# A change to a kernel

A Trainium2 kernel in raw Bass. Each change is traced through the code before it is run; then its result is given, and at the end why.

## The inputs

From the reference program:

~~~python
D_MODEL = 1024
BATCH = 1
SEQ = 512
DEPTH = 2
CHUNK = 64
N_A = DEPTH // 2
N_B = DEPTH - N_A
CONV_WIDTH = 3
N_HEADS = 16
HEAD_DIM = D_MODEL // N_HEADS
D_FF = -(-8 * D_MODEL // (3 * 256)) * 256
Q_BLOCK = 128
N_MOD = 6
LN_EPS = 1e-5
DEEPNORM_ALPHA = (2.0 * DEPTH) ** 0.25
DEEPNORM_BETA = (8.0 * DEPTH) ** -0.25
DEPTH_2 = 1
MLA_HEADS = 4
QK_NOPE = 128
QK_ROPE = 64
V_HEAD = 128
Q_LORA = 256
KV_LORA = 256
QK_HEAD = QK_NOPE + QK_ROPE
MLA_WIDTH = MLA_HEADS * V_HEAD
HG_HEADS = 4
HG_DK = 128
HG_DV = 128
HG_FDIM = HG_HEADS * HG_DK
HG_WIDTH = HG_HEADS * HG_DV
D_MIX = MLA_WIDTH + HG_WIDTH
D_FF_2 = -(-8 * D_MODEL // (3 * 256)) * 256
PLE_DIM = 256
ROPE_THETA = 10000.0
EPS = 1e-6
IN_SIZES = (Q_LORA, KV_LORA, QK_ROPE, HG_FDIM, HG_FDIM, HG_FDIM, HG_WIDTH, HG_WIDTH)
D_IN = sum(IN_SIZES)
IN_SPLITS = tuple(int(v) for v in np.cumsum(IN_SIZES)[:-1])
_drawn_inputs = setup_inputs
def setup_inputs(seed=0):
    out = dict(first_inputs(seed))
    for name, value in second_inputs(seed + 1).items():
        if name != "x":
            out[name + "_2"] = value
    return out
def setup_inputs(seed=0):
    import zlib
    import numpy as np
    out = dict(_drawn_inputs(seed))
    spreads = {}
    factors = {'b_ada': 3.555,
     'b_ada_kv': 8.0,
     'w_k': 3.313,
     'w_f': 8.0,
     'b_f': 4.729,
     'attn_w_q': 3.316,
     'g_qa_2': 8.0,
     'g_kva_2': 8.0,
     'g_qn_2': 8.0,
     'g_kn_2': 8.0,
     'lb_param_2': 64.0,
     'g_ple_2': 200.0,
     'g_hgo_2': 8.0,
     'g_ffn_2': 7.414,
     'p_2': 3.195,
     'w_ple_gate_2': 4.554,
     'w_ple_proj_2': 3.2}
    for name, (base, spread) in spreads.items():
        noise = np.random.default_rng([zlib.crc32(name.encode()), seed]).standard_normal(out[name].shape)
        drawn = base * np.exp(spread * noise) if base else spread * noise
        out[name] = __import__('jax').numpy.asarray(drawn.astype(out[name].dtype))
    for name, factor in factors.items():
        out[name] = (out[name] * factor).astype(out[name].dtype)
    return out
~~~

## The kernel

This version passes the check below. Parts that the changes do not touch are left out, as marked.

~~~python
from contextlib import ExitStack
import numpy as np
import concourse.bass as bass
from concourse import mybir
F32 = mybir.dt.float32
F32R = mybir.dt.float32r
I32 = mybir.dt.int32
ALU = mybir.AluOpType
ACT = mybir.ActivationFunctionType
AX = mybir.AxisListType
P = 128
S = 512
D = 1024
DT = D // P
TT = S // P
F = 2816
FT = F // P
FFN_PARTS = ((0, 12), (12, 10))
ALPHA = 4.0 ** 0.25
LN_EPS, RMS_EPS = 1e-5, 1e-6
FOX_HEADS, FOX_DIM = 16, 64
MLA_HEADS, NOPE, ROPE, VH = 4, 128, 64, 128
QK_HEAD = NOPE + ROPE
HG_HEADS, CHUNK = 4, 64
NCH = S // CHUNK
MASKED = -1e30
COL = 256
SLOT = 2048
GS = 1024
C_IDENT, C_ONES, C_MEAN, C_MASK, C_TRIF, C_TRIB, C_ROT, C_RESET, C_FREQ = 0, 128, 256, 384, 512, 576, 640, 704, 1216
C_COLS = 1217
# ... lines 32 to 58 left out
class Queue:
    def __init__(self, sem):
        self.sem, self.items, self.count = sem, [], 0
    def do(self, emit, *after):
        self.count += 1
        self.items.append((emit, list(flat(after)), self.sem, 1))
        return (self.sem, self.count)
    def quiet(self, emit, *after):
        self.items.append((emit, list(flat(after)), None, 0))
    def dma(self, out, in_, sem, *after):
        self.items.append((lambda e: e.dma_start(out, in_), list(flat(after)), sem, 16))
# ... lines 70 to 73 left out
        for emit, after, sem, by in self.items:
# ... lines 75 to 86 left out
    def mm(self, out, w, x, start, stop, *after, signal=False, shared=False):
        put = self.do if signal else self.quiet
        return put(lambda e: e.matmul(out, w, x, start=start, stop=stop, skip_group_check=shared), *after)
    def turn(self, out, x, ident, *after, signal=False):
        put = self.do if signal else self.quiet
        return put(lambda e: e.transpose(out, x, ident), *after)
class VecQueue(Queue):
    def tt(self, out, a, b, op, *after):
        return self.do(lambda e: e.tensor_tensor(out, a, b, op), *after)
    def ts(self, out, a, s1, op0, s2, op1, *after):
        if op1 is None:
            return self.do(lambda e: e.tensor_scalar(out, a, s1, None, op0), *after)
        return self.do(lambda e: e.tensor_scalar(out, a, s1, s2, op0, op1), *after)
    def stt(self, out, a, s, b, op0, op1, *after):
        return self.do(lambda e: e.scalar_tensor_tensor(out=out, in0=a, scalar=s, in1=b, op0=op0, op1=op1), *after)
    def copy(self, out, a, *after):
        return self.do(lambda e: e.tensor_copy(out, a), *after)
# ... lines 104 to 106 left out
    def act(self, out, a, func, *after, scale=1.0, bias=0.0, accum=None):
        return self.do(lambda e: e.activation(out, a, func, bias=bias, scale=scale, accum_out=accum), *after)
class Buf:
    def __init__(self, ap, home=None, start=0):
        self.ap, self.home, self.start, self.ready, self.free = ap, home, start, [], []
    @property
    def old(self):
        return self.ready + self.free
    def wrote(self, *marks):
        self.ready, self.free = list(marks), []
    def read(self, *marks):
        self.free += marks
class Ring:
    def __init__(self, bufs):
        self.bufs, self.n = bufs, 0
    def next(self):
        self.n += 1
        return self.bufs[(self.n - 1) % len(self.bufs)]
# ... lines 125 to 129 left out
def wide(ap):
    return ap.unsqueeze(2).to_broadcast((P, NCH, CHUNK))
def take_over(new, old):
    for a, b in zip(new, old):
        a.ready, a.free = [], list(b.old)
def program(nc, t, out):
    with ExitStack() as ctx:
        sem = lambda name: ctx.enter_context(nc.semaphore(name))
# ... lines 138 to 141 left out
        def at(name, cols, dt, offset=None):
            if offset is None:
                offset = place[0]
                place[0] += (cols * 4 + 63) // 64 * 64
            h = nc.alloc_sbuf_tensor_at(name, [P, cols], dt, offset=offset)
            return h, offset
        def tiles(h, n):
            return [Buf(h[:, i * S:(i + 1) * S], h, i * S) for i in range(n)]
        w_raw = [at(f"w_raw{i}", SLOT, F32)[0] for i in range(3)]
        w_hi = [at(f"w_hi{i}", SLOT, F32R)[0] for i in range(2)]
        w_lo = [at(f"w_lo{i}", SLOT, F32R)[0] for i in range(2)]
        X = tiles(at("stream", DT * S, F32)[0], DT)
# ... lines 154 to 156 left out
        A = tiles(at("operand_scratch", 2 * DT * S, F32, off)[0], 2 * DT)
        gh, off = at("hidden_hi", 12 * S, F32R)
        gl, off2 = at("hidden_lo", 12 * S, F32R)
        G_hi, G_lo = tiles(gh, 12), tiles(gl, 12)
        G = tiles(at("hidden_scratch", 24 * S, F32, off)[0], 24)
        eh, off = at("scratch", 22 * S, F32)
        E = tiles(eh, 22)
        m_raw = [Buf(at(f"mod_raw{i}", 2 * GS, F32, off + i * 2 * GS * 4)[0]) for i in range(2)]
        m_acc = [Buf(at(f"mod_acc{i}", GS, F32, off + (4 + i) * GS * 4)[0]) for i in range(2)]
        cst = at("constants", C_COLS, F32)[0]
        vecs = at("vectors", 256, F32)[0]
        mods = at("modulations", 14 * DT, F32)[0]
        cols = at("columns", 256, F32)[0]
        c_act = at("c_act", 8, F32)[0]
        diag = at("diagonals", TT * P, F32)[0]
# ... lines 172 to 178 stand in the diff
        ident, ones, mean_w = (cst[:, c:c + P] for c in (C_IDENT, C_ONES, C_MEAN))
        ones_col = cst[:, C_ONES:C_ONES + 1]
        s_small, s_x, s_pos, s_p, s_wf, s_out = (sem(n) for n in ("s_small", "s_x", "s_pos", "s_p", "s_wf", "s_out"))
        small = [0]
        def load_small(dst, src, *after):
            small[0] += 16
            sp.dma(dst, src, s_small, *after)
        rowbuf = [Buf(G[16].ap), Buf(G[17].ap)]
        m_zero = [dve.do(lambda e, b=b: e.memset(b.ap[:, 0:P], 0.0)) for b in rowbuf]
        COLUMN = {}
        def rows(table, names):
            r = 0
            for name in names:
                src = t[name]
# ... lines 193 to 218 left out
        def vcol(name, i=0, n=1, rows=P):
            c = COLUMN[name] + i
            return vecs[0:rows, c:c + n]
# ... lines 222 to 225 left out
        class Modulation:
            def __init__(self):
                self.loaded, self.step_n, self.pending = 0, 0, None
                self.sems = [sem("mod_load0"), sem("mod_load1")]
                self.ready = {}
                self.vec_ready = None
            def load(self):
# ... lines 233 to 240 left out
                sp.dma(b.ap[:, :].rearrange("p (k n) -> p k n", k=2), src, self.sems[g % 2], b.old)
# ... lines 242 to 316 left out
        for name, c0 in (("z_v", Z0 + 3 * 512), ("z_q", Z0), ("z_g", Z0 + 4 * 512),
                         ("z_ff", Z0 + 512), ("z_fb", Z0 + 2 * 512)):
# ... lines 319 to 328 left out
        class Weights:
            def __init__(self):
                self.sems = [sem(f"w_load{i}") for i in range(3)]
                self.total = [0, 0, 0]
                self.raw_ready, self.raw_used, self.split, self.used = {}, {}, {}, {}
                self.n = 0
            def load(self, j):
                if j >= len(plan) or j in self.raw_ready:
                    return
                s = j % 3
                for dst, src in plan[j][3]:
                    sp.dma(dst(w_raw[s]), src, self.sems[s], self.raw_used.get(j - 3))
                    self.total[s] += 16
                self.raw_ready[j] = (self.sems[s], self.total[s])
            def cut(self, j):
                if j >= len(plan) or j in self.split:
                    return
                n = plan[j][1] * plan[j][2]
                raw, hi, lo = w_raw[j % 3][:, 0:n], w_hi[j % 2][:, 0:n], w_lo[j % 2][:, 0:n]
                before = self.used.get(j - 2)
                m_hi = act.act(hi, raw, ACT.Copy, self.raw_ready[j], before)
# ... lines 350 to 364 stand in the diff
                _, kt, cols_, _ = plan[i]
                ck = Chunk()
                ck.hi = w_hi[i % 2][:, 0:kt * cols_].rearrange("p (k n) -> p k n", k=kt)
                ck.lo = w_lo[i % 2][:, 0:kt * cols_].rearrange("p (k n) -> p k n", k=kt)
                ck.kt, ck.ready, ck.i = kt, self.split[i], i
                return ck
            def done(self, ck, mark):
                self.used[ck.i] = mark
        wts = Weights()
        lin = Ring(B[0:4])
        def product(name, hi, lo, ntiles, banks=None, start=True, stop=True, ck=None):
            ck = ck or wts.take(name)
            banks = banks or [lin.next() for _ in range(ntiles)]
            for k in range(ck.kt):
                for n, b in enumerate(banks):
                    wh, wl = (w[:, k, n * P:(n + 1) * P] for w in (ck.hi, ck.lo))
                    first = start and k == 0
                    last = k == ck.kt - 1
                    pe.mm(b.ap[:, :], wh, hi[k].ap, first, False, ck.ready, hi[k].ready, b.old if first else None)
                    pe.mm(b.ap[:, :], wl, hi[k].ap, False, False)
                    m = pe.mm(b.ap[:, :], wh, lo[k].ap, False, stop and last, lo[k].ready,
                              signal=last)
# ... lines 387 to 393 left out
        def product_tokens(name, hi, lo, store, ck=None, pick=None, n=COL, ring=None):
            ck = ck or wts.take(name)
            ring = ring or lin
            pick = pick or (lambda w, k: w[:, k, :])
            for i in range(TT):
                b = ring.next()
                for k in range(ck.kt):
                    xh, xl = hi[k].ap[:, i * P:(i + 1) * P], lo[k].ap[:, i * P:(i + 1) * P]
                    last = k == ck.kt - 1
# ... lines 403 to 410 left out
            wts.done(ck, m)
        def split_tile(full, hi, lo, rows=slice(0, P), low=pool):
            m1 = act.act(hi.ap[rows, :], full.ap[rows, :], ACT.Copy, full.ready, hi.old)
            m2 = low.tt(lo.ap[rows, :], full.ap[rows, :], hi.ap[rows, :].bitcast(F32), ALU.subtract,
                        full.ready, m1, lo.old)
            full.read(m1, m2)
            hi.wrote(m1)
# ... lines 418 to 436 stand in the diff
            m = act.act(r, r, ACT.Exp, m, scale=-0.5)
            m1 = dve.tt(w, r, r, ALU.mult, m)
            m1 = dve.tt(w, w, v, ALU.mult, m1)
            m1 = dve.ts(w, w, -0.5, ALU.mult, 1.5, ALU.add, m1)
            return dve.tt(r, r, w, ALU.mult, m1)
        def spread(r, bank, ready):
            for i in range(TT):
                m1 = dve.ts(diag[:, i * P:(i + 1) * P], ident, r[:, i:i + 1], ALU.mult, None, None, ready, d_diag.old)
            d_diag.wrote(m1)
            for i in range(TT):
                m = pe.mm(bank.ap[:, i * P:(i + 1) * P], ones, diag[:, i * P:(i + 1) * P], True, True,
                          m1, bank.old, signal=(i == TT - 1))
            d_diag.read(m)
            bank.wrote(m)
            return m1
        def inverse_root(n, eps, sums=None, bank=None, log=False):
            sums, bank = sums or B[5], bank or B[4]
# ... lines 454 to 462 left out
        d_stat, d_diag = Buf(None), Buf(None)
        full_ring = Ring(E[13:16])
        def operand(scale, shift, ready):
            for d in range(DT):
                a, b = scale[:, d:d + 1], shift[:, d:d + 1]
                full = full_ring.next()
                m0 = pool.ts(full.ap, X[d].ap, a, ALU.mult, b, ALU.add, X[d].ready, full.old, ready)
# ... lines 470 to 484 left out
        def add_up(d):
# ... lines 486 to 492 left out
            E[12].wrote(m)
            X[d].read(m)
        def normalise():
            m = pe.mm(B[4].ap[:, :], mean_w, E[12].ap, True, True, E[12].ready, B[4].old, signal=True)
            E[12].read(m)
            B[4].wrote(m)
            for d in range(DT):
# ... lines 500 to 506 stand in the diff
                X[d].wrote(m)
                B[4].read(m)
        col_n = [0]
        def column(n=DT):
            c = col_n[0]
            col_n[0] = c + n
# ... lines 513 to 530 left out
        def residual(name, hi, lo, gate, gate_ready, after_tile, kparts=1):
            for j in range(DT // 2):
                banks = None
                for h in range(kparts):
                    ck = wts.take(name)
                    banks = product(None, hi[h * ck.kt:], lo[h * ck.kt:], 2, banks, h == 0, h == kparts - 1, ck=ck)
# ... lines 537 to 585 left out
        for b in G_hi + G_lo:
            b.free += [(pe.sem, pe.count)]
# ... lines 588 to 672 left out
        m1 = act.act(wf_hi, wf_ap, ACT.Copy, (s_wf, 16))
        m2 = dve.tt(wf_lo, wf_ap, wf_hi.bitcast(F32), ALU.subtract, (s_wf, 16), m1)
# ... lines 675 to 694 left out
        R = slice(0, FOX_HEADS)
# ... lines 696 to 698 left out
        m1 = act.act(fe.ap[R, :], fz.ap[R, :], ACT.Abs, m, fe.old)
        m1 = act.act(fe.ap[R, :], fe.ap[R, :], ACT.Exp, m1, scale=-1.0)
        m1 = dve.ts(fe.ap[R, :], fe.ap[R, :], 1.0, ALU.add, None, None, m1)
        m1 = act.act(fe.ap[R, :], fe.ap[R, :], ACT.Ln, m1)
        m = dve.ts(fz.ap[R, :], fz.ap[R, :], 0.0, ALU.min, None, None, m1)
        m = dve.tt(fz.ap[R, :], fz.ap[R, :], fe.ap[R, :], ALU.subtract, m, m1)
        m0 = dve.do(lambda e: e.memset(fe.ap[R, :], 1.0), m)
# ... lines 706 to 807 left out
        for b in G_hi + G_lo:
            b.free += [(pe.sem, pe.count)]
# ... lines 810 to 821 left out
        def rms_operand(gain):
            inverse_root(D, RMS_EPS)
            for d in range(DT):
                full = full_ring.next()
                m = dve.stt(full.ap, X[d].ap, gain[:, d:d + 1], B[4].ap[:, :], ALU.mult, ALU.mult,
                            X[d].ready, B[4].ready, full.old)
                full.wrote(m)
                X[d].read(m)
# ... lines 830 to 836 stand in the diff
            square_tile(d)
        rms_operand(vcol("g_mix_2", 0, DT))
        RR = slice(0, ROPE)
        rope_cos, rope_sin = E[18], E[19]
        ang, turns = E[16], E[17]
        pos_i = turns.ap.bitcast(I32)
        sp.dma(pos_i[RR, :], t["positions_2"].to_broadcast((ROPE, S)), s_pos, turns.old)
# ... lines 844 to 856 left out
        m1 = act.act(rope_sin.ap[RR, :], ang.ap[RR, :], ACT.Sin, m, rope_sin.old)
        m = act.act(turns.ap[RR, :], ang.ap[RR, :], ACT.Abs, m)
        m = dve.ts(turns.ap[RR, :], turns.ap[RR, :], -1.0, ALU.mult, float(np.pi / 2), ALU.add, m)
        m2 = act.act(rope_cos.ap[RR, :], turns.ap[RR, :], ACT.Sin, m, rope_cos.old)
# ... lines 861 to 864 left out
        c0 = COLUMN["lb_param_2"]
# ... lines 866 to 868 left out
        m0 = dve.tt(e0, l0, lmax, ALU.subtract, m)
        m1 = dve.tt(e1, l1, lmax, ALU.subtract, m)
        m0 = act.act(e0, e0, ACT.Exp, m0)
        m1 = act.act(e1, e1, ACT.Exp, m1)
# ... lines 873 to 877 left out
        hq, ff, fb_, hg = G[4:8], G[8:12], G[16:20], G[20:24]
        hv, lat, kr = E[0:4], E[4:8], E[8]
        v2 = view(hv, TT, S)
# ... lines 881 to 895 left out
        hv_marks = []
# ... lines 897 to 914 left out
        take_over(A, H_hi + H_lo)
        for b in A:
            b.free += [(pe.sem, pe.count)]
        take_over(H_hi[0:4] + H_lo[0:4], A[0:4] + A[8:12])
        lat_hi = [Buf(G_hi[k].ap) for k in range(4)]
        lat_lo = [Buf(G_lo[k].ap) for k in range(4)]
# ... lines 921 to 936 stand in the diff
                    m = dve.stt(full.ap, x.ap, vcol(gain, k), wide_bank.ap[:, :], ALU.mult, ALU.mult,
                                x.old, wide_bank.ready)
                    full.wrote(m)
# ... lines 940 to 969 stand in the diff
                    pe.mm(b.ap[:, :], ck.hi[:, k, c], xh.ap, k == 0, False, ck.ready, xh.ready, b.old)
                    pe.mm(b.ap[:, :], ck.lo[:, k, c], xh.ap, False, False)
# ... lines 972 to 990 stand in the diff
                    marks.append(m)
                vh_old, marks = vh.old, []
# ... lines 993 to 1015 stand in the diff
                    b.wrote(m)
                    for x in (qn, qr, kn, kr):
                        x.read(m)
                    m = dve.do(lambda e, b=b, i=i, pr=pr: e.tensor_tensor_reduce(
                        pr.ap, b.ap[:, :], rk.ap, 1.0, -3.0e38, ALU.mult, ALU.max, mx[:, i:i + 1]),
                        b.ready, rk.ready, pr.old, d_mla.old)
                    b.read(m)
                    rk.read(m)
# ... lines 1024 to 1047 stand in the diff
                    PT[j].read(m)
                vh.read(m)
                wide_bank.wrote(m)
                m1 = act.act(H_hi[h].ap, wide_bank.ap[:, :], ACT.Copy, wide_bank.ready, H_hi[h].old)
                m2 = dve.tt(H_lo[h].ap, wide_bank.ap[:, :], H_hi[h].ap.bitcast(F32), ALU.subtract, wide_bank.ready, m1,
                            H_lo[h].old)
                wide_bank.read(m1, m2)
# ... lines 1055 to 1207 stand in the diff
        for b in G_hi + G_lo:
            b.free += [(pe.sem, pe.count), (dve.sem, dve.count), (act.sem, act.count), (pool.sem, pool.count)]
        ffn("ffn2", None, None, square_tile)
        rms_operand(vcol("g_ple_2", 0, DT))
        p_nat = view(E, TT, 2 * P)
        e_old = [b.old for b in E[0:2]]
        sp.dma(p_nat, t["p_2"].rearrange("l a (i p) d -> p (l a i) d", p=P), s_p, e_old)
        for k in range(2):
            b = B[6]
            for i in range(TT):
                m = pe.turn(b.ap[:, i * P:(i + 1) * P], p_nat[:, i, k * P:(k + 1) * P], ident, (s_p, 16), b.old,
                            signal=(i == TT - 1))
# ... lines 1220 to 1225 left out
        E[0].free += [(pe.sem, pe.count)]
        E[1].free += [(pe.sem, pe.count)]
        proj = E[2:10]
        ck = wts.take("ple_proj")
# ... lines 1230 to 1306 left out
~~~

## The check

Each version is built for the chip and then run in the instruction-level simulator with its race detector on. The run must end, and the outputs must be finite and agree with the reference within bounds. A version can fail by a data race, a semaphore race, a deadlock, NaN or inf, wrong values, a read of memory that it has not written, or a refusal by the build. The simulator fills memory that was never written with NaN and refuses most reads of bytes that still belong to an earlier tile.

## Change 1, to the kernel above

~~~diff
--- before.py
+++ after.py
@@ -172,7 +172,7 @@
         stat = at("stats", 128, F32)[0]
         sel = at("selectors", P, F32)[0]
         lows = at("lower_bounds", 64, F32)[0]
-        decay = at("decay", 16, F32)[0]
+        decay = at("decay", 32, F32)[0]
         fgate_hi = at("forget_w_hi", DT * FOX_HEADS, F32R)[0]
         fgate_lo = at("forget_w_lo", DT * FOX_HEADS, F32R)[0]
         B = [Buf(ctx.enter_context(nc.psum_tensor(f"bank{i}", [P, S], F32))) for i in range(8)]
@@ -350,15 +350,14 @@
                 m_lo = dve.tt(lo, raw, hi.bitcast(F32), ALU.subtract, self.raw_ready[j], m_hi, before)
                 self.raw_used[j] = [m_hi, m_lo]
                 self.split[j] = [m_hi, m_lo]
-            def take(self, name, ahead=True):
+            def take(self, name, ahead=True, further=3):
                 i = self.n
                 self.n += 1
                 assert plan[i][0] == name, (plan[i][0], name)
                 self.load(i)
                 self.cut(i)
-                self.load(i + 1)
-                self.load(i + 2)
-                self.load(i + 3)
+                for j in range(1, further + 1):
+                    self.load(i + j)
                 if ahead:
                     self.cut(i + 1)
                 mod.step()
@@ -418,19 +417,23 @@
             hi.read(m2)
             lo.wrote(m2)
         sq_ring = Ring(E[20:22])
-        def add_squares(ap, rows, ready, first, last, bank=None, c0=0, clear=True):
-            bank = bank or B[5]
+        def square(ap, rows, ready):
             sq = sq_ring.next()
-            m = act.act(sq.ap[0:rows, :], ap, ACT.Square, ready, sq.old)
-            sq.wrote(m)
+            sq.wrote(act.act(sq.ap[0:rows, :], ap, ACT.Square, ready, sq.old))
+            return sq
+        def sum_squares(sq, rows, first, last, bank, c0=0, clear=True):
             for i in range(TT):
                 start = first and i == 0 and clear
-                m2 = pe.mm(bank.ap[:, c0 + i:c0 + i + 1], sq.ap[0:rows, i * P:(i + 1) * P],
-                           cst[0:rows, C_ONES:C_ONES + 1], start, last, sq.ready, bank.old if start else None,
-                           signal=(i == TT - 1), shared=True)
-            sq.read(m2)
+                m = pe.mm(bank.ap[:, c0 + i:c0 + i + 1], sq.ap[0:rows, i * P:(i + 1) * P],
+                          cst[0:rows, C_ONES:C_ONES + 1], start, last, sq.ready, bank.old if start else None,
+                          signal=(i == TT - 1), shared=True)
+            sq.read(m)
             if last:
-                bank.wrote(m2)
+                bank.wrote(m)
+        def add_squares(ap, rows, ready, first, last, bank=None):
+            sq = square(ap, rows, ready)
+            m = sq.ready
+            sum_squares(sq, rows, first, last, bank or B[5])
             return m
         def root_log(v, r, w, m):
             m = act.act(r, v, ACT.Ln, m)
@@ -500,7 +503,7 @@
                 m = dve.tt(X[d].ap, X[d].ap, B[4].ap[:, :], ALU.subtract, B[4].ready, X[d].old)
                 X[d].wrote(m)
                 B[4].read(m)
-                X[d].read(add_squares(X[d].ap, P, X[d].ready, d == 0, d == DT - 1))
+                X[d].read(*add_squares(X[d].ap, P, X[d].ready, d == 0, d == DT - 1))
             inverse_root(D, LN_EPS)
             for d in range(DT):
                 m = dve.tt(X[d].ap, X[d].ap, B[4].ap[:, :], ALU.mult, B[4].ready, X[d].old)
@@ -830,7 +833,7 @@
                 B[4].read(m)
                 split_tile(full, H_hi[d], H_lo[d], low=dve if d % 2 else pool)
         def square_tile(d):
-            X[d].read(add_squares(X[d].ap, P, X[d].ready, d == 0, d == DT - 1))
+            X[d].read(*add_squares(X[d].ap, P, X[d].ready, d == 0, d == DT - 1))
         for d in range(DT):
             m = dve.ts(X[d].ap, X[d].ap, gl_[:, d:d + 1], ALU.mult, bl_[:, d:d + 1], ALU.add, X[d].old)
             X[d].wrote(m)
@@ -921,16 +924,25 @@
         take_over(lat_hi, G[0:4])
         take_over(lat_lo, G[12:16])
         act.preload("natural_log_exp_and_others")
+        ckq = wts.take("mla_q", ahead=False, further=1)
+        ckv = wts.take("mla_kv", ahead=False, further=0)
+        Z = []
+        for ck in (ckq, ckv):
+            Z += tiles(w_raw[ck.i % 3], SLOT // S)
+            for b in Z[-SLOT // S:]:
+                b.free = list(wts.raw_used[ck.i])
+        d_mla = Buf(None)
         def latent_attention():
             sums, wide_bank, two = B[2], B[3], Ring(B[0:2])
-            qn_ring, P_ring, PT = Ring([E[4], E[6]]), Ring([E[13], E[14]]), A[4:8]
-            kn, qr, vh, rk = E[11], E[9], E[12], E[15]
+            qn_ring, qr_ring, kn_ring = Ring([E[4], E[6]]), Ring([E[9], Z[6]]), Ring([E[11], Z[7]])
+            probs, PT = [E[13], E[14], Z[4], Z[5]], A[4:8]
+            vh, rk = E[12], E[15]
             rot_tmp = rk
             pt = view(PT, TT, S)
             for half, gain in ((0, "g_qa_2"), (1, "g_kva_2")):
                 for k in range(2):
                     x = lat[2 * half + k]
-                    x.read(add_squares(x.ap, P, x.ready, k == 0, k == 1, sums))
+                    x.read(*add_squares(x.ap, P, x.ready, k == 0, k == 1, sums))
                 inverse_root(2 * P, RMS_EPS, sums, wide_bank, log=True)
                 for k in range(2):
                     x, full = lat[2 * half + k], lat[2 * half + k]
@@ -940,30 +952,31 @@
                     wide_bank.read(m)
                     split_tile(full, lat_hi[2 * half + k], lat_lo[2 * half + k])
                 yield
-            def rotate(x, dst):
+            def turned(x):
                 m = pe.mm(wide_bank.ap[RR, :], cst[RR, C_ROT:C_ROT + ROPE], x.ap[RR, :], True, True, x.ready,
                           wide_bank.old, signal=True)
+                x.read(m)
                 wide_bank.wrote(m)
+            def rotated(x):
                 y = rot_tmp
                 m = dve.tt(y.ap[RR, :], wide_bank.ap[RR, :], rope_sin.ap[RR, :], ALU.mult, wide_bank.ready,
                            rope_sin.ready, y.old)
                 y.wrote(m)
                 wide_bank.read(m)
-                m = dve.tt(dst.ap[RR, :], x.ap[RR, :], rope_cos.ap[RR, :], ALU.mult, x.old, rope_cos.ready, dst.old)
+                m = dve.tt(x.ap[RR, :], x.ap[RR, :], rope_cos.ap[RR, :], ALU.mult, x.old, rope_cos.ready)
                 rope_cos.read(m)
-                m = dve.tt(dst.ap[RR, :], dst.ap[RR, :], y.ap[RR, :], ALU.add, m, y.ready)
+                m = dve.tt(x.ap[RR, :], x.ap[RR, :], y.ap[RR, :], ALU.add, m, y.ready)
                 rope_sin.read(m)
                 y.read(m)
-                dst.wrote(m)
-            kr.read(add_squares(kr.ap[RR, :], ROPE, kr.ready, True, True, sums))
+                x.wrote(m)
+            kr.read(*add_squares(kr.ap[RR, :], ROPE, kr.ready, True, True, sums))
             m_kr = dve.copy(stat[:, 96:96 + TT], sums.ap[:, 0:TT], sums.ready)
             sums.read(m_kr)
             m = dve.ts(kr.ap[RR, :], kr.ap[RR, :], vcol("g_kn_2", 1, rows=ROPE), ALU.mult, None, None, kr.old)
             kr.wrote(m)
-            rotate(kr, kr)
+            turned(kr)
+            rotated(kr)
             yield
-            ckq = wts.take("mla_q", ahead=False)
-            ckv = wts.take("mla_kv", ahead=False)
             def project(ck, c, x0, b):
                 for k in range(2):
                     xh, xl = lat_hi[x0 + k], lat_lo[x0 + k]
@@ -972,19 +985,43 @@
                     m = pe.mm(b.ap[:, :], ck.hi[:, k, c], xl.ap, False, k == 1, xl.ready, signal=(k == 1))
                 b.wrote(m)
                 return m
-            for h in range(MLA_HEADS):
-                qn = qn_ring.next()
+            heads = {}
+            def project_head(h):
+                qn, qr, kn = qn_ring.next(), qr_ring.next(), kn_ring.next()
+                heads[h] = (qn, qr, kn)
+                later = None
                 for part, (dst, rows_, src, x0, gain, gi) in enumerate((
                         (qn, P, ckq, 0, "g_qn_2", 0), (qr, ROPE, ckq, 0, "g_qn_2", 1), (kn, P, ckv, 2, "g_kn_2", 0))):
                     b = two.next()
-                    m_ck = project(src, slice(h * COL + (P if part == 1 else 0), h * COL + (P if part == 1 else 0) + P), x0, b)
-                    m1 = add_squares(b.ap[0:rows_, :], rows_, b.ready, part != 1, part != 0, sums,
-                                     c0=(TT if part == 2 else 0), clear=(part == 0))
+                    c = h * COL + (P if part == 1 else 0)
+                    m_ck = project(src, slice(c, c + P), x0, b)
+                    wts.done(src, m_ck)
+                    sq = square(b.ap[0:rows_, :], rows_, b.ready)
+                    m1 = sq.ready
                     m2 = dve.ts(dst.ap[0:rows_, :], b.ap[0:rows_, :], vcol(gain, gi, rows=rows_), ALU.mult, None, None,
                                 b.ready, m1, dst.old)
-                    b.read(m1, m2)
+                    b.read(*m1, m2)
                     dst.wrote(m2)
-                wts.used[ckq.i] = m_ck
+                    if later:
+                        sum_squares(*later)
+                    later = (sq, rows_, part != 1, part != 0, sums, TT if part == 2 else 0, part == 0)
+                    yield
+                sum_squares(*later)
+            def roots(h):
+                m = dve.tt(w8[:, TT:2 * TT], sums.ap[:, TT:2 * TT], stat[:, 96:96 + TT], ALU.add, sums.ready, d_mla.old, m_kr)
+                m1 = dve.ts(v8[:, 0:TT], sums.ap[:, 0:TT], 1.0 / QK_HEAD, ALU.mult, RMS_EPS, ALU.add, sums.ready, d_mla.old)
+                sums.read(m, m1)
+                m = dve.ts(v8[:, TT:2 * TT], w8[:, TT:2 * TT], 1.0 / QK_HEAD, ALU.mult, RMS_EPS, ALU.add, m)
+                m = root_log(v8, r8, w8, [m, m1])
+                m_rq = dve.ts(rq[:, 0:TT], r8[:, 0:TT], QK_HEAD ** -0.5, ALU.mult, None, None, m)
+                m_rn = dve.ts(rq[:, TT:2 * TT], r8[:, 0:TT], -QK_HEAD ** -0.5, ALU.mult, None, None, m_rq)
+                return m, m_rq, m_rn
+            v8, r8, w8, rq, mx, rs = (stat[:, c:c + n] for c, n in ((48, 8), (56, 8), (64, 8), (72, 8), (80, 4), (84, 4)))
+            yield from project_head(0)
+            for h in range(MLA_HEADS):
+                qn, qr, kn = heads[h]
+                m_roots, m_rq, m_rn = roots(h)
+                turned(qr)
                 def keep(i, b):
                     m = act.act(vh.ap[:, i * P:(i + 1) * P], b.ap[:, 0:P], ACT.Copy, b.ready, vh_old)
                     b.read(m)
@@ -993,23 +1030,15 @@
                 product_tokens(None, lat_hi[2:4], lat_lo[2:4], keep, ck=ckv, n=P, ring=two,
                                pick=lambda w, k: w[:, k, h * COL + P:(h + 1) * COL])
                 vh.wrote(*marks)
+                rotated(qr)
                 yield
-                v8, r8, w8, rq, mx, rs = (stat[:, c:c + n] for c, n in ((48, 8), (56, 8), (64, 8), (72, 8), (80, 4), (84, 4)))
-                m = dve.tt(w8[:, TT:2 * TT], sums.ap[:, TT:2 * TT], stat[:, 96:96 + TT], ALU.add, sums.ready, d_mla.old, m_kr)
-                m1 = dve.ts(v8[:, 0:TT], sums.ap[:, 0:TT], 1.0 / QK_HEAD, ALU.mult, RMS_EPS, ALU.add, sums.ready, d_mla.old)
-                sums.read(m, m1)
-                m = dve.ts(v8[:, TT:2 * TT], w8[:, TT:2 * TT], 1.0 / QK_HEAD, ALU.mult, RMS_EPS, ALU.add, m)
-                m = root_log(v8, r8, w8, [m, m1])
-                m_rq = dve.ts(rq[:, 0:TT], r8[:, 0:TT], QK_HEAD ** -0.5, ALU.mult, None, None, m)
-                m_rn = dve.ts(rq[:, TT:2 * TT], r8[:, 0:TT], -QK_HEAD ** -0.5, ALU.mult, None, None, m)
-                rotate(qr, qr)
-                spread(r8[:, TT:2 * TT], wide_bank, m)
+                d_mla.free.append(spread(r8[:, TT:2 * TT], wide_bank, m_roots))
                 m = act.act(rk.ap, wide_bank.ap[:, :], ACT.Copy, wide_bank.ready, rk.old)
                 wide_bank.read(m)
                 rk.wrote(m)
                 yield
                 for i in range(TT):
-                    b, pr = two.next(), P_ring.next()
+                    b, pr = two.next(), probs[i]
                     q = slice(i * P, (i + 1) * P)
                     pe.mm(b.ap[:, :], qn.ap[:, q], kn.ap, True, False, qn.ready, kn.ready, b.old)
                     m = pe.mm(b.ap[:, :], qr.ap[RR, q], kr.ap[RR, :], False, True, qr.ready, kr.ready, signal=True)
@@ -1024,24 +1053,37 @@
                     m = dve.tt(mx[:, i:i + 1], mx[:, i:i + 1], rq[:, TT + i:TT + i + 1], ALU.mult, m, m_rn)
                     m = act.act(pr.ap, pr.ap, ACT.Exp, m, m_rq, bias=mx[:, i:i + 1], scale=rq[:, i:i + 1],
                                 accum=rs[:, i:i + 1])
-                    m_e = m
-                    m = dve.do(lambda e, i=i: e.reciprocal(rs[:, i:i + 1], rs[:, i:i + 1]), m)
-                    m = pool.ts(pr.ap, pr.ap, rs[:, i:i + 1], ALU.mult, None, None, m)
                     pr.wrote(m)
-                    m_last = m
                     if i % 2 == 1:
                         yield
+                m = dve.do(lambda e: e.reciprocal(rs, rs), m)
+                for i in range(TT):
+                    m1 = pool.ts(probs[i].ap, probs[i].ap, rs[:, i:i + 1], ALU.mult, None, None, m, probs[i].ready)
+                    probs[i].wrote(m1)
+                d_mla.wrote(m1)
+                if h + 1 < MLA_HEADS:
+                    yield from project_head(h + 1)
+                for i in range(TT):
+                    pr, b = probs[i], two.next()
+                    q = slice(i * P, (i + 1) * P)
                     for j in range(TT):
-                        m = pe.turn(sums.ap[:, j * P:(j + 1) * P], pr.ap[:, j * P:(j + 1) * P], ident, pr.ready,
-                                    sums.old, signal=(j == TT - 1))
+                        m = pe.turn(b.ap[:, j * P:(j + 1) * P], pr.ap[:, j * P:(j + 1) * P], ident, pr.ready,
+                                    b.old, signal=(j == TT - 1))
                     pr.read(m)
-                    sums.wrote(m)
-                    m = act.act(pt[:, :, q], sums.ap[:, :].rearrange("p (j n) -> p j n", j=TT), ACT.Copy, sums.ready,
-                                [x.old for x in PT] if i == 0 else None)
-                    sums.read(m)
-                d_mla.wrote(m_last)
+                    b.wrote(m)
+                    src = b.ap[:, :].rearrange("p (j n) -> p j n", j=TT)
+                    pt_old = [x.old for x in PT] if i == 0 else pt_old
+                    put = act.act(pt[:, :, q], src, ACT.Copy, b.ready, pt_old) if i % 2 == 0 else \
+                        dve.copy(pt[:, :, q], src, b.ready, pt_old)
+                    b.read(put)
+                    if i == 0:
+                        pt_ready = []
+                    pt_ready.append(put)
+                    if i == 1:
+                        yield
                 for x in PT:
-                    x.wrote(m)
+                    x.wrote(*pt_ready)
+                yield
                 for j in range(TT):
                     m = pe.mm(wide_bank.ap[:, :], vh.ap[:, j * P:(j + 1) * P], PT[j].ap, j == 0, j == TT - 1,
                               PT[j].ready, vh.ready, wide_bank.old if j == 0 else None, signal=True)
@@ -1055,153 +1097,188 @@
                 H_hi[h].wrote(m1)
                 H_hi[h].read(m2)
                 H_lo[h].wrote(m2)
+        ch = lambda ap: ap.rearrange("p (n c) -> p n c", n=NCH)
+        fwd_out = E[16]
+        class Scan:
+            def __init__(self, direction, scratch, banks):
+                self.fwd = direction == 0
+                self.kk, self.bs, self.eq, self.ek, self.el, self.am = scratch
+                self.even, self.odd = banks
+                self.f_all = ff if self.fwd else fb_
+                self.decay, self.total = decay[:, 16 * direction:16 * direction + 8], decay[:, 16 * direction + 8:16 * direction + 16]
+                self.d_decay = Buf(None)
+                self.am.wrote(dve.do(lambda e: e.memset(self.am.ap, 0.0), self.am.old))
+            def logs(self, h):
+                self.f, kk, lf = self.f_all[h], self.kk, self.el
+                m = pool.ts(kk.ap, self.f.ap, -1.0, ALU.mult, 1.0, ALU.add, self.f.ready, kk.old)
+                kk.wrote(m)
+                m1 = act.act(lf.ap, self.f.ap, ACT.Ln, self.f.ready, lf.old)
+                lf.wrote(m1)
+                self.f.read(m, m1)
+            def sums(self, h):
+                bs, lf, eq, el = self.bs, self.el, self.eq, self.el
+                m = dve.do(lambda e: e.tensor_tensor_scan(bs.ap, cst[:, C_RESET:C_RESET + S], lf.ap, 0.0, ALU.mult, ALU.add),
+                           lf.ready, bs.old)
+                if not self.fwd:
+                    m1 = dve.tt(lf.ap, lf.ap, bs.ap, ALU.subtract, m, lf.ready)
+                    m0 = dve.copy(self.total, ch(bs.ap)[:, :, CHUNK - 1], m, self.d_decay.old)
+                    m = dve.tt(ch(bs.ap), ch(lf.ap), wide(self.total), ALU.add, m0, m1)
+                bs.wrote(m)
+                self.last = CHUNK - 1 if self.fwd else 0
+                mid = CHUNK // 2 - 1 if self.fwd else CHUNK // 2
+                m1 = dve.tt(ch(eq.ap), ch(bs.ap), wide(ch(bs.ap)[:, :, mid]), ALU.subtract, m, eq.old)
+                eq.wrote(m1)
+                m2 = dve.tt(ch(el.ap), wide(ch(bs.ap)[:, :, self.last]), ch(bs.ap), ALU.subtract, m, lf.old)
+                el.wrote(m2)
+                bs.read(m1, m2)
+            def exps(self, h):
+                bs, eq, ek, el = self.bs, self.eq, self.ek, self.el
+                m1 = act.act(ek.ap, eq.ap, ACT.Exp, eq.ready, ek.old, scale=-1.0)
+                ek.wrote(m1)
+                m2 = act.act(eq.ap, eq.ap, ACT.Exp, m1)
+                eq.wrote(m2)
+                el.wrote(act.act(el.ap, el.ap, ACT.Exp, el.ready))
+                m5 = act.act(self.decay, ch(bs.ap)[:, :, self.last], ACT.Exp, bs.ready, self.d_decay.old)
+                self.d_decay.wrote(m5)
+                bs.wrote(act.act(bs.ap, bs.ap, ACT.Exp, bs.old, m5))
+            def operands(self, h):
+                bs, eq, ek, el, kk, q = self.bs, self.eq, self.ek, self.el, self.kk, hq[h]
+                m1 = dve.tt(ek.ap, ek.ap, kk.ap, ALU.mult, ek.ready, kk.ready)
+                ek.wrote(m1)
+                m2 = dve.tt(eq.ap, eq.ap, q.ap, ALU.mult, eq.ready, q.ready)
+                eq.wrote(m2)
+                m3 = pool.tt(el.ap, el.ap, kk.ap, ALU.mult, el.ready, kk.ready)
+                el.wrote(m3)
+                m4 = pool.tt(bs.ap, bs.ap, q.ap, ALU.mult, bs.ready, q.ready)
+                bs.wrote(m4)
+                kk.read(m1, m3)
+                q.read(m2, m4)
+            def pairs(self, h):
+                b, ek, eq, am, el, kt_ = self.even, self.ek, self.eq, self.am, self.el, self.kk
+                for n in range(NCH):
+                    r, c = slice(CHUNK * (n % 2), CHUNK * (n % 2) + CHUNK), slice(n * CHUNK, (n + 1) * CHUNK)
+                    o = slice(n // 2 * CHUNK, n // 2 * CHUNK + CHUNK)
+                    m = pe.mm(b.ap[r, o], ek.ap[:, c], eq.ap[:, c], True, True, ek.ready, eq.ready, b.old,
+                              signal=(n == NCH - 1))
+                b.wrote(m)
+                ek.read(m)
+                eq.read(m)
+                c0 = C_TRIF if self.fwd else C_TRIB
+                for half in range(2):
+                    r = slice(half * CHUNK, (half + 1) * CHUNK)
+                    m = dve.tt(am.ap[r, :].rearrange("p (i c) -> p i c", i=TT)[:, :, half * CHUNK:(half + 1) * CHUNK],
+                               b.ap[r, 0:TT * CHUNK].rearrange("p (i c) -> p i c", i=TT),
+                               cst[r, c0:c0 + CHUNK].unsqueeze(1).to_broadcast((CHUNK, TT, CHUNK)), ALU.mult, b.ready, am.old)
+                    b.read(m)
+                am.wrote(m)
+                b = self.odd
+                for i in range(TT):
+                    m = pe.turn(b.ap[:, i * P:(i + 1) * P], el.ap[:, i * P:(i + 1) * P], ident, el.ready, b.old,
+                                signal=(i == TT - 1))
+                b.wrote(m)
+                el.read(m)
+                m = act.act(kt_.ap, b.ap[:, :], ACT.Copy, b.ready, kt_.old)
+                b.read(m)
+                kt_.wrote(m)
+            def states(self, h):
+                kt_, st0, st1 = self.kk, self.f, self.el
+                banks = (self.even, self.odd)
+                old = [b.old for b in banks]
+                for n in range(NCH):
+                    b = banks[n % 2]
+                    r = slice(CHUNK * (n % 2), CHUNK * (n % 2) + CHUNK)
+                    m = pe.mm(b.ap[:, n // 2 * P:(n // 2 + 1) * P], kt_.ap[r, n // 2 * P:(n // 2 + 1) * P],
+                              v2[r, n // 2, h * P:(h + 1) * P], True, True, kt_.ready, hv_marks, old[n % 2], signal=True)
+                    b.wrote(m)
+                kt_.read(m)
+                self.state = {}
+                self.where = lambda n: (st0 if n < 4 else st1).ap[:, n % 4 * P:(n % 4 + 1) * P]
+                st_old = st0.old + st1.old
+                order = list(range(NCH)) if self.fwd else list(range(NCH))[::-1]
+                m = None
+                for a_, n in zip(order, order[1:]):
+                    b = banks[a_ % 2]
+                    kv = b.ap[:, a_ // 2 * P:(a_ // 2 + 1) * P]
+                    if not self.state:
+                        m = dve.copy(self.where(n), kv, b.ready, st_old)
+                    else:
+                        m = dve.stt(self.where(n), self.where(a_), self.decay[:, a_:a_ + 1], kv, ALU.mult, ALU.add, m,
+                                    self.d_decay.ready, b.ready)
+                    self.state[n] = m
+                self.even.read(m)
+                self.odd.read(m)
+                self.d_decay.read(m)
+                st0.wrote(m)
+                st1.wrote(m)
+            def output(self, h):
+                outs, am, eb = self.even, self.am, self.bs
+                for i in range(TT):
+                    c = slice(i * P, (i + 1) * P)
+                    m = pe.mm(outs.ap[:, c], v2[:, i, h * P:(h + 1) * P], am.ap[:, c], True, False, am.ready, hv_marks,
+                              outs.old if i == 0 else None, shared=True)
+                    before = [n for n in (2 * i, 2 * i + 1) if n in self.state]
+                    for n in before:
+                        c = slice(n * CHUNK, (n + 1) * CHUNK)
+                        m = pe.mm(outs.ap[:, c], self.where(n), eb.ap[:, c], False, n == before[-1], self.state[n],
+                                  eb.ready, signal=True, shared=True)
+                outs.wrote(m)
+                for x in (am, self.f, self.el, eb):
+                    x.read(m)
+                return outs
+        r_hi, r_lo = [], []
+        def finish(h, scan):
+            o, b, outs = fwd_out, scan.odd, scan.even
+            m = dve.tt(o.ap, outs.ap[:, :], o.ap, ALU.add, outs.ready, o.ready)
+            outs.read(m)
+            o.wrote(m)
+            sq = square(o.ap, P, o.ready)
+            o.read(*sq.ready)
+            yield
+            sum_squares(sq, P, True, True, b)
+            v, r, w = (stat[:, 4 * i:4 * i + TT] for i in range(3))
+            m = dve.ts(v, b.ap[:, 0:TT], 1.0 / P, ALU.mult, RMS_EPS, ALU.add, b.ready, d_stat.old)
+            b.read(m)
+            m = root_log(v, r, w, m)
+            yield
+            d_stat.wrote(spread(r, b, m))
+            m = dve.stt(o.ap, o.ap, vcol("g_hgo_2", h), b.ap[:, :], ALU.mult, ALU.mult, o.old, b.ready)
+            b.read(m)
+            m = dve.tt(o.ap, o.ap, hg[h].ap, ALU.mult, m, hg[h].ready)
+            o.wrote(m)
+            hg[h].read(m)
+            yield
+            r_hi.append(Buf(G_hi[4 + h].ap))
+            r_lo.append(Buf(G_hi[8 + h].ap))
+            take_over([r_hi[h], r_lo[h]], [hq[h], ff[h]])
+            split_tile(o, r_hi[h], r_lo[h])
+        def recurrence():
+            forward = Scan(0, A[12:16] + [E[5], E[17]], B[4:6])
+            backward = Scan(1, [E[7], E[10]] + Z[0:4], B[6:8])
+            tail = iter(())
+            for h in range(HG_HEADS):
+                for stage in (Scan.logs, Scan.sums, Scan.exps, Scan.operands, Scan.pairs, Scan.states):
+                    for scan in (forward, backward):
+                        stage(scan, h)
+                    next(tail, None)
+                    yield
+                b = forward.output(h)
+                m = act.act(fwd_out.ap, b.ap[:, :], ACT.Copy, b.ready, fwd_out.old)
+                b.read(m)
+                fwd_out.wrote(m)
+                backward.output(h)
                 yield
-        d_mla, d_decay = Buf(None), Buf(None)
-        ch = lambda ap: ap.rearrange("p (n c) -> p n c", n=NCH)
-        am = E[17]
-        am.wrote(dve.do(lambda e: e.memset(am.ap, 0.0), am.old))
-        kk, bs, eq, ek, eb, el, lf, fwd_out = A[12:16] + [E[5], E[7], E[10], E[16]]
-        kt_, st0, st1 = lf, kk, bs
-        def scan_head(h, direction, outs):
-            fwd = direction == 0
-            f = (ff if fwd else fb_)[h]
-            order = list(range(NCH)) if fwd else list(range(NCH))[::-1]
-            m = pool.ts(kk.ap, f.ap, -1.0, ALU.mult, 1.0, ALU.add, f.ready, kk.old)
-            kk.wrote(m)
-            m1 = act.act(lf.ap, f.ap, ACT.Ln, f.ready, lf.old)
-            lf.wrote(m1)
-            f.read(m, m1)
-            m = dve.do(lambda e: e.tensor_tensor_scan(bs.ap, cst[:, C_RESET:C_RESET + S], lf.ap, 0.0, ALU.mult, ALU.add),
-                       lf.ready, bs.old)
-            if not fwd:
-                m = dve.tt(lf.ap, lf.ap, bs.ap, ALU.subtract, m, lf.ready)
-                m0 = dve.copy(decay[:, 8:16], ch(bs.ap)[:, :, CHUNK - 1], m, d_decay.old)
-                m = dve.tt(ch(bs.ap), ch(lf.ap), wide(decay[:, 8:16]), ALU.add, m0)
-            lf.wrote(m)
-            bs.wrote(m)
-            last = CHUNK - 1 if fwd else 0
-            mid = CHUNK // 2 - 1 if fwd else CHUNK // 2
-            at_last, at_mid = wide(ch(bs.ap)[:, :, last]), wide(ch(bs.ap)[:, :, mid])
-            m = dve.tt(ch(eq.ap), ch(bs.ap), at_mid, ALU.subtract, bs.ready, eq.old)
-            m1 = act.act(ek.ap, eq.ap, ACT.Exp, m, ek.old, scale=-1.0)
-            m2 = act.act(eq.ap, eq.ap, ACT.Exp, m1)
-            m3_ = dve.tt(ch(el.ap), at_last, ch(bs.ap), ALU.subtract, bs.ready, el.old)
-            m3 = act.act(el.ap, el.ap, ACT.Exp, m3_)
-            m4 = act.act(eb.ap, bs.ap, ACT.Exp, bs.ready, eb.old)
-            m5 = act.act(decay[:, 0:NCH], ch(bs.ap)[:, :, last], ACT.Exp, bs.ready, d_decay.old)
-            d_decay.wrote(m5)
-            q = hq[h]
-            m = dve.tt(eq.ap, eq.ap, q.ap, ALU.mult, m2, q.ready)
-            eq.wrote(m)
-            q.read(m)
-            m = dve.tt(ek.ap, ek.ap, kk.ap, ALU.mult, m1, kk.ready)
-            ek.wrote(m)
-            kk.read(m)
-            m = pool.tt(eb.ap, eb.ap, q.ap, ALU.mult, m4, q.ready)
-            eb.wrote(m)
-            q.read(m)
-            m = pool.tt(el.ap, el.ap, kk.ap, ALU.mult, m3, kk.ready)
-            el.wrote(m)
-            kk.read(m)
-            bs.read(m3_, m4, m5)
-            yield
-            b = B[5]
-            for n in range(NCH):
-                r, c = slice(CHUNK * (n % 2), CHUNK * (n % 2) + CHUNK), slice(n * CHUNK, (n + 1) * CHUNK)
-                o = slice(n // 2 * CHUNK, n // 2 * CHUNK + CHUNK)
-                m = pe.mm(b.ap[r, o], ek.ap[:, c], eq.ap[:, c], True, True, ek.ready, eq.ready, b.old, signal=(n == NCH - 1))
-            b.wrote(m)
-            ek.read(m)
-            eq.read(m)
-            tri = cst[:, (C_TRIF if fwd else C_TRIB):(C_TRIF if fwd else C_TRIB) + CHUNK]
-            for half in range(2):
-                r = slice(half * CHUNK, (half + 1) * CHUNK)
-                m = dve.tt(am.ap[r, :].rearrange("p (i c) -> p i c", i=TT)[:, :, half * CHUNK:(half + 1) * CHUNK],
-                           b.ap[r, 0:TT * CHUNK].rearrange("p (i c) -> p i c", i=TT),
-                           tri[r, :].unsqueeze(1).to_broadcast((CHUNK, TT, CHUNK)), ALU.mult, b.ready, am.old)
-                b.read(m)
-            am.wrote(m)
-            b = B[4]
-            for i in range(TT):
-                m = pe.turn(b.ap[:, i * P:(i + 1) * P], el.ap[:, i * P:(i + 1) * P], ident, el.ready, b.old,
-                            signal=(i == TT - 1))
-            b.wrote(m)
-            el.read(m)
-            m = act.act(kt_.ap, b.ap[:, :], ACT.Copy, b.ready, kt_.old)
-            b.read(m)
-            kt_.wrote(m)
-            for n in range(NCH):
-                b = B[6 + n % 2]
-                r = slice(CHUNK * (n % 2), CHUNK * (n % 2) + CHUNK)
-                m = pe.mm(b.ap[:, n // 2 * P:(n // 2 + 1) * P], kt_.ap[r, n // 2 * P:(n // 2 + 1) * P],
-                          v2[r, n // 2, h * P:(h + 1) * P], True, True, kt_.ready, hv_marks, b.old if n < 2 else None,
-                          signal=(n >= NCH - 2))
-                if n >= NCH - 2:
-                    b.wrote(m)
-            kt_.read(m)
-            yield
-            state = {}
-            where = lambda n: (st0 if n < 4 else st1).ap[:, n % 4 * P:(n % 4 + 1) * P]
-            st_old = st0.old + st1.old
-            m = None
-            for a_, n in zip(order, order[1:]):
-                kv = B[6 + a_ % 2].ap[:, a_ // 2 * P:(a_ // 2 + 1) * P]
-                if not state:
-                    m = dve.copy(where(n), kv, B[6 + a_ % 2].ready, st_old)
-                else:
-                    m = dve.stt(where(n), where(a_), decay[:, a_:a_ + 1], kv, ALU.mult, ALU.add, m, d_decay.ready,
-                                B[6 + a_ % 2].ready)
-                state[n] = m
-            B[6].read(m)
-            B[7].read(m)
-            d_decay.read(m)
-            st0.wrote(m)
-            st1.wrote(m)
-            for i in range(TT):
-                c = slice(i * P, (i + 1) * P)
-                pe.mm(outs.ap[:, c], v2[:, i, h * P:(h + 1) * P], am.ap[:, c], True, False, am.ready, hv_marks,
-                      outs.old if i == 0 else None, shared=True)
-                before = [n for n in (2 * i, 2 * i + 1) if n in state]
-                for n in before:
-                    c = slice(n * CHUNK, (n + 1) * CHUNK)
-                    m = pe.mm(outs.ap[:, c], where(n), eb.ap[:, c], False, n == before[-1], state[n], eb.ready,
-                              signal=True, shared=True)
-            outs.wrote(m)
-            for x in (am, st0, st1, eb):
-                x.read(m)
-        r_hi, r_lo = [], []
-        def recurrence():
-            for h in range(HG_HEADS):
-                yield from scan_head(h, 0, B[4])
-                m = act.act(fwd_out.ap, B[4].ap[:, :], ACT.Copy, B[4].ready, fwd_out.old)
-                B[4].read(m)
-                fwd_out.wrote(m)
-                yield
-                yield from scan_head(h, 1, B[4])
-                o = fwd_out
-                m = dve.tt(o.ap, B[4].ap[:, :], o.ap, ALU.add, B[4].ready, o.ready)
-                B[4].read(m)
-                o.wrote(m)
-                o.read(add_squares(o.ap, P, o.ready, True, True, B[5]))
-                inverse_root(P, RMS_EPS, B[5], B[5], log=True)
-                m = dve.stt(o.ap, o.ap, vcol("g_hgo_2", h), B[5].ap[:, :], ALU.mult, ALU.mult, o.old, B[5].ready)
-                B[5].read(m)
-                m = dve.tt(o.ap, o.ap, hg[h].ap, ALU.mult, m, hg[h].ready)
-                o.wrote(m)
-                hg[h].read(m)
-                r_hi.append(Buf(G_hi[4 + h].ap))
-                r_lo.append(Buf(G_hi[8 + h].ap))
-                take_over([r_hi[h], r_lo[h]], [hq[h], ff[h]])
-                split_tile(o, r_hi[h], r_lo[h])
+                tail = finish(h, backward)
+                next(tail)
+            for _ in tail:
                 yield
         attention, recur = latent_attention(), recurrence()
-        for _ in range(3):
-            next(attention)
         live = [recur, attention]
         while live:
             for g in list(live):
                 if next(g, "end") == "end":
                     live.remove(g)
+        for ck in (ckq, ckv):
+            wts.raw_used[ck.i] = [b.old for b in Z]
         residual("mix_o", H_hi[0:4] + r_hi, H_lo[0:4] + r_lo, None, None, square_tile)
         rms_operand(vcol("g_ffn_2", 0, DT))
         take_over(G_hi + G_lo, G)
~~~

### Trace

1. The hunks, in order:
- `decay` grows from 16 to 32 columns, 64 more bytes per partition.
- `take` gains `further`.
- `add_squares` is divided into `square` (ring E[20:22]) and `sum_squares`, and returns a list of marks.
- Three callers star that list.
- `mla_q` and `mla_kv` are taken earlier, and `Z` makes eight tiles of their two raw weight slots.
- `latent_attention` gets new rings, `project_head`, `roots`, four `probs` tiles and transposes through B[0:2].
- `scan_head` becomes class `Scan`, with two directions on B[4:6] and B[6:8].
- `finish` is a tail generator.
- The driver drops `for _ in range(3): next(attention)`.
- `raw_used` is replaced after both generators end.

2. Space and weights. Growth is 64 bytes. Let ckq.i = i. The take of i-1 used `further=3`, so i, i+1 and i+2 were already loaded, and i+2 sits in the third slot. `take("mla_q", further=1)` loads nothing new, and `further=0` adds nothing. Could a load land under `Z`? The first load into slot i%3 is i+3, issued by the take of `mix_o`, after `wts.raw_used[ck.i] = [b.old for b in Z]`. `Z[-SLOT // S:]` is `Z[-4:]`, and each tile starts with `raw_used` (both cut marks) in `free`. This closes.

3. w_hi/w_lo reuse. Cutting i+2 waits on `used[i]`. `wts.done(src, m_ck)` leaves head 3's part 1 mark there, the last reader of ckq. For ckv, `product_tokens` sets the last mark. Closed.

4. Banks in `Scan`. `states` writes B[4+n%2] or B[6+n%2], with `old` taken before the loop, and `b.wrote(m)` leaves the last matmul of each bank as `ready`. The first DVE read of a bank therefore waits for n = 6 or 7, so no PE write overlaps it. In `pairs`, the even bank is read by DVE and the odd one by ACT, each after a signalled last PE instruction. Attention stays in B[0:4]. No collision shows.

5. `Scan.sums`, same-engine order. Forward: the scan m waits `lf.ready`; eq and el wait m. Backward: m1 waits the scan, m0 waits it and `d_decay.old`, and the bs write waits m0 and m1. Each DVE read-after-write carries a semaphore, which the Trainium skill's Vector engine page requires even on one engine. Closed.

6. Square ring of two. `project_head` holds `later` across a yield while `finish` also takes a ring buffer. Can a third square overwrite a pending one? Recurrence uses 7 steps per head, so `finish` squares in steps 8, 15, 22 and 29. Attention yields: latents 1 and 2, kr 3, head 0 parts 4, 5, 6, then 7, 8, 9, 10; head 1 parts 11, 12, 13; then 14, 15, 16, 17, 18, 19; head 2 parts 20, 21, 22. In round 22 recurrence runs first: part 1's square from attention step 21 is pending, `finish(2)` takes the other buffer, and part 2 then gets part 1's buffer back before `sum_squares(*later)`. That sum reads part 2's squares through the shared `sq.ready`. There is no race, but head 2's q norm gets rows 0:64 of kn's squares instead of qr's. This is a finite fault.

7. Who owns E[5] and E[7] at the start? `lat = E[4:8]`, so lat[1] is E[5] and lat[3] is E[7], the same `Buf` objects. The scans are `Scan(0, A[12:16] + [E[5], E[17]], B[4:6])`, whose `el` is E[5], and `Scan(1, [E[7], E[10]] + Z[0:4], B[6:8])`, whose `kk` is E[7]. The old driver ran three attention steps first, which consumed all four latents. Those lines are gone, and `live = [recur, attention]` starts with recurrence.

8. Round 1 by hand. Recurrence runs `logs(0)`: forward `act.act(lf.ap, self.f.ap, ACT.Ln, ..., lf.old)` writes E[5]; backward `pool.ts(kk.ap, ...)` writes E[7]. Both wait only for earlier marks, and no attention read is yet recorded. Attention step 1 then squares lat[0] and lat[1], the latter now holding ln f, waiting on `x.ready`, which is the Ln mark. Then `dve.stt(full.ap, x.ap, vcol(gain, k), wide_bank...)` writes back in place, so E[5] becomes ln f times gain over rms. Each access waits on the shared marks, so the corruption is ordered and no race arises.

9. Round 2. Recurrence `sums(0)` forward scans `lf.ap` = E[5], waiting on `lf.ready`, now the stt mark. It sums gained, normalised values instead of ln f. `g_qa_2` is scaled by 8. With ln f about -0.7 on channels with a low bound, and a joint rms under 1, a step is several units; about 32 steps from the middle give -100 to -300. Does that overflow? `act.act(ek.ap, eq.ap, ACT.Exp, ..., scale=-1.0)` computes exp of the negated difference, and fp32 exp exceeds its range above about 88. So `ek` takes inf, and `eq` on the same positions takes 0.

10. Consequence. `operands` multiplies `ek` by kk, and `pairs` multiplies inf with eq values that can be 0, giving NaN. The triangular mask multiplies, so it does not remove it: NaN times 0 stays NaN. It passes into `am`, the output bank and `fwd_out`. The base gain and the bound's exact spread stand in unprinted lines; with a base gain near 1 the overflow follows, and with a much smaller one the result would be finite and wrong.

11. Round 2, other side. Attention step 2 normalises lat[3] = E[7], holding 1-f, so the key latent is wrong too. Backward `operands` later multiplies by that tile as kk.

12. Weighing. No race, deadlock or space fault was found. The lost head start is certain on every schedule, since it is fixed at trace time, and it damages both latents and the forward decay from the first head. The ring reuse of step 6 comes later and is milder. The forecast is inf or NaN from the forward `Exp` of head 0, with finite wrong values as the alternative if the gains are small.

Verdict before the run: it produces NaN or inf (chance of passing: 2 in 100).

### Result

The version produced NaN or inf.

~~~text
NonfiniteError: dt.float32@operand_scratch_59_set+7168:[[8192, 128], [1, 512]]_acted has 9155 nonfinite elements, 13.96942138671875%
~~~

## Trying a fix

Steps 7 to 9 found this fault. Offset 7168 with row 8192 is A[14], forward `eq`; `_acted` likely marks an Exp, and 9155 elements (13.969%) are nonfinite. Attention needs its three leading steps back; two would free E[5] and E[7] but leave step 6's ring clash possible at head 3.

~~~diff
--- before.py
+++ after.py
@@ -1273,4 +1273,6 @@
                 yield
         attention, recur = latent_attention(), recurrence()
+        for _ in range(3):
+            next(attention)
         live = [recur, attention]
         while live:
~~~

Both latents and `kr` are consumed before `logs(0)` claims E[5] and E[7]. The shift also clears step 6: `finish` now squares after attention steps 10, 17, 24 and 31. None falls between two parts of a head; at 31 only the final pending sum follows. No space changes. The remaining risk is a second fault in the rewritten code that the nonfinite stop hid. Chance of passing: 87 in 100.

The patched version passed the check.

The run confirms that the patched order passes within the bounds; the patched version was not run on a chip. The patch cures the fault and gives up only the interleaving of attention's first three steps with recurrence. That it also avoids step 6's ring clash follows from the recount alone.

## Why change 1 failed

The code decides the case: marks order accesses as they are traced, so a reused tile needs its last reader traced before the new writer. Before the change, the three advance steps of attention protected these lines, because they traced the last read of all four latents before any scan wrote. The wrong order is fixed in the instruction streams, so a chip would be harmed too.

The trace in hindsight. The forecast was right. Steps 7 and 8 decided it, and step 9 carried it to the exponential. The size in step 9, "-100 to -300", was a guess; the result settles that nonfinite values occur, not that size. Step 10 rested on left-out gains. Whether the message reports the input of an exponential or the output of the in-place one stays open.

The ring reuse of step 6 recounts correctly for round 22 of the failing version. In the patched version three advance steps put head 2's parts in rounds 17, 18 and 19 and head 3's in rounds 26, 27 and 28, so `finish` never takes a ring buffer between two parts of a head.

To carry over. When a change reorders interleaved generators or drops advance steps, check each scratch tile's aliases: every last read of the old contents must be traced before the first write of the new. Also count how far shared rings advance while a buffer is held across a `yield`.
